# A change to a kernel

A Trainium2 kernel in Tile for eight cores. Each change is traced through the code before it is run; then its result is given, and at the end why.

## The inputs

From the reference program:

~~~python
D_MODEL = 1024
BATCH = 1
SEQ = 512
DEPTH = 2
LRU_WIDTH = D_MODEL // 2
LRU_BLOCKS = 8
LRU_BLOCK = LRU_WIDTH // LRU_BLOCKS
CONV_WIDTH = 4
LRU_C = 8.0
RET_HEADS = 8
RET_DIM = 64
RET_WIDTH = RET_HEADS * RET_DIM
RET_CHUNK = 128
RET_THETA = 10000.0
AB_IN = 2 * LRU_WIDTH + 4 * RET_WIDTH
AB_OUT = LRU_WIDTH + RET_WIDTH
NSA_HEADS = 16
NSA_KV_GROUPS = 4
NSA_HEAD_DIM = 64
NSA_REP = NSA_HEADS // NSA_KV_GROUPS
KV_WIDTH = NSA_KV_GROUPS * NSA_HEAD_DIM
CMP_LEN = 32
CMP_STRIDE = 16
SLC_LEN = 64
SLC_TOPK = 16
WINDOW = 512
NSA_QBLOCK = 32
ROPE_THETA = 500000.0
ROT_DIM = NSA_HEAD_DIM // 4
NSA_IN = NSA_HEADS * NSA_HEAD_DIM + 6 * KV_WIDTH + 3 * NSA_HEADS
FFN_HIDDEN = ((8 * D_MODEL // 3 + 255) // 256) * 256
EPS = 1e-6
NEG = -1e30
BIG = 1e30
N_EVEN = (DEPTH + 1) // 2
N_ODD = DEPTH // 2
kernel_name = 'hybrid_rglru_retention_nsa'
~~~

The reference program's inputs, by name, type and shape, before any split over the cores:

~~~text
x: bfloat16 [1, 512, 1024]
attn_norm: bfloat16 [2, 1024]
ab_w_in: bfloat16 [1, 1024, 3072]
conv_w: bfloat16 [1, 4, 512]
conv_b: bfloat16 [1, 512]
gate_a_w: bfloat16 [1, 8, 64, 64]
gate_a_b: bfloat16 [1, 512]
gate_x_w: bfloat16 [1, 8, 64, 64]
gate_x_b: bfloat16 [1, 512]
lru_lambda: bfloat16 [1, 512]
ab_w_out: bfloat16 [1, 1024, 1024]
nsa_w_in: bfloat16 [1, 1024, 2608]
cmp_pe_k: bfloat16 [1, 32, 64]
cmp_k_w1: bfloat16 [1, 2048, 64]
cmp_k_w2: bfloat16 [1, 64, 64]
cmp_pe_v: bfloat16 [1, 32, 64]
cmp_v_w1: bfloat16 [1, 2048, 64]
cmp_v_w2: bfloat16 [1, 64, 64]
nsa_w_out: bfloat16 [1, 1024, 1024]
ffn_norm: bfloat16 [2, 1024]
ffn_w1: bfloat16 [2, 1024, 2816]
ffn_w3: bfloat16 [2, 1024, 2816]
ffn_w2: bfloat16 [2, 2816, 1024]
final_norm: bfloat16 [1024]
~~~

## The kernel

This version passes the check below. Parts that the changes do not touch are left out, as marked.

~~~python
import math
import numpy as np
import ml_dtypes
import concourse.bass as bass
from concourse import mybir
BF = mybir.dt.bfloat16
F32 = mybir.dt.float32
AF = mybir.ActivationFunctionType
OP = mybir.AluOpType
AX = mybir.AxisListType
GROUP = [list(range(8))]
EPS = 1e-6
BIGNEG = -float(2.0 ** 100)
CORES = ("core_a", "core_b", "hbm")
def input_shard_spec():
    return {
        "x": (None, CORES, None),
        "conv_w": (None, None, CORES),
        "conv_b": (None, CORES),
        "gate_a_w": (None, CORES, None, None),
        "gate_a_b": (None, CORES),
        "gate_x_w": (None, CORES, None, None),
# ... lines 23 to 27 left out
def _bf(a):
    return np.ascontiguousarray(a).astype(ml_dtypes.bfloat16)
def _tables():
    t = {}
    t["ident"] = np.eye(128)
    k = np.arange(128)[:, None]
    q = np.arange(128)[None, :]
# ... lines 35 to 65 left out
    t["q31"] = np.repeat(q31, 2, 1)
    names = ["ident", "rcos", "rsin", "rperm", "ncos", "nsin", "nperm", "mask", "maskc", "q31"]
    cols, off = {}, 0
    for n in names:
        cols[n] = (off, t[n].shape[1])
        off += t[n].shape[1]
    big = np.concatenate([t[n] for n in names], 1)
    dec = np.zeros((8, 128, 512))
    for h in range(8):
        lg = math.log1p(-(2.0 ** (-5.0 - h)))
        d = np.arange(512)[None, :] - np.arange(128)[:, None]
        dec[h] = np.where(d >= 0, np.exp(np.maximum(d, 0) * lg), 0.0)
    return cols, _bf(big), _bf(dec.reshape(8 * 128, 512))
def kernel(tc, ins, outs):
    nc = tc.nc
    cols, big_np, dec_np = _tables()
    big_d = nc.inline_tensor(big_np, name="const_tables")
    dec_d = nc.inline_tensor(dec_np, name="const_decay")
    nbig = big_np.shape[1]
    out = outs[0]
    def gate(dma, after):
        tc.add_manual_dep(dma.ins, after.ins.name,
                          mybir.DependencyInfo(mybir.DependencyClass.Sync, mybir.DependencyReason.DATA),
                          reason="pace weight loads")
    from contextlib import ExitStack
    with ExitStack() as st:
        W = st.enter_context(tc.sbuf_pool(name="weights", bufs=1))
        T = st.enter_context(tc.sbuf_pool(name="work", bufs=1))
        T2 = st.enter_context(tc.sbuf_pool(name="work2", bufs=2))
        st.enter_context(tc.manual_schedule(engines={mybir.EngineType.Activation, mybir.EngineType.SP, mybir.EngineType.DVE}))
        pid = nc.sync.partition_id()
        xm = T.tile([64, 1024], BF, name="xm")
        nc.sync.dma_start(out=xm[:], in_=ins["x"][0])
        gain_r = W.tile([40, 128], BF, name="gain_r")
        nc.scalar.dma_start(out=gain_r[0:16], in_=ins["attn_norm"].rearrange("l (k p) -> (l k) p", p=128))
        big = W.tile([128, nbig], BF, name="big")
        nc.sync.dma_start(out=big[:, 0:128], in_=big_d[:, 0:128])
        nab = cols["rperm"][0] + 128
        def tab(n):
            o, w = cols[n]
            return big[:, o:o + w]
        ident = tab("ident")
        small = W.tile([128, 16], BF, name="small")
        nc.vector.memset(small[:], 0.0)
        gw = W.tile([128, 128], BF, name="gw")
        nc.vector.memset(gw[:], 0.0)
        nc.scalar.dma_start(out=small[64:128, 6:7], in_=ins["lru_lambda"].rearrange("o c -> c o"), allow_slow_non_contiguous=True)
        wab = W.tile([128, 8, 384], BF, name="wab")
        dec = W.tile([128, 512], BF, name="dec")
        pe_r = W.tile([32, 128], BF, name="pe_r")
        order = [1, 0, 2, 3, 5, 4]
        def load_wab(i):
            eng, p_ = nc.sync, pid
            return eng.dma_start(
                out=wab[:, :, i * 64:(i + 1) * 64],
                in_=ins["ab_w_in"][0, :, bass.ds(p_ * 64 + order[i] * 512, 64)].rearrange("(k p) c -> p k c", p=128))
# ... lines 122 to 129 left out
        def load_late():
            r = [nc.sync.dma_start(out=big[:, 128:nab], in_=big_d[:, 128:nab]), load_wab(5), load_wab(4)]
            r.append(nc.sync.dma_start(out=dec[:], in_=dec_d[bass.ds(pid * 128, 128), :]))
            nc.sync.dma_start(out=gain_r[16:32], in_=ins["ffn_norm"].rearrange("l (k p) -> (l k) p", p=128))
            nc.sync.dma_start(out=gain_r[32:40], in_=ins["final_norm"].rearrange("(k p) -> k p", p=128))
            nc.sync.dma_start(out=pe_r[:, 0:64], in_=ins["cmp_pe_k"][0])
            nc.sync.dma_start(out=pe_r[:, 64:128], in_=ins["cmp_pe_v"][0])
            return r
        ones = W.tile([128, 128], BF, name="ones")
        nc.vector.memset(ones[:], 1.0)
        avg = W.tile([128, 128], BF, name="avg")
        nc.vector.memset(avg[:], 1.0 / 1024)
        ones_f = W.tile([128, 1], F32, name="ones_f")
        nc.vector.memset(ones_f[:], 1.0)
        eps = W.tile([128, 1], F32, name="eps")
        nc.vector.memset(eps[:], EPS)
        avgf = W.tile([128, 1], F32, name="avgf")
        nc.vector.memset(avgf[:], 1.0 / 128)
        avg64 = W.tile([128, 128], BF, name="avg64")
        nc.vector.memset(avg64[:], 1.0 / 64)
        wos, w1, w3 = {}, {}, {}
        w2 = W.tile([128, 8, 3, 1024], BF, name="w2")
        w2s = [w2, w2]
        wn = W.tile([128, 8, 518], BF, name="wn")
        c1 = W.tile([128, 32, 128], BF, name="c1")
        c2k = W.tile([128, 128], BF, name="c2k")
        nc.vector.memset(c1[:], 0.0)
        nc.vector.memset(c2k[:], 0.0)
        c2v = W.tile([128, 64], BF, name="c2v")
        nc.vector.memset(c2v[:], 0.0)
        hid2 = W.tile([128, 8, 64], BF, name="hid2")
        nc.gpsimd.memset(hid2[:], 0.0)
        def load_wo():
            r = []
            wo = wos[0] = W.tile([128, 8, 1024], BF, tag="wo", name="wo")
            for q in range(4):
                for half in range(2):
                    r.append(nc.sync.dma_start(
                        out=wo[half * 64:half * 64 + 64, 2 * q:2 * q + 2],
                        in_=ins["ab_w_out"][0, half * 512 + q * 128:half * 512 + q * 128 + 128, :].rearrange("(r p) n -> p r n", p=64)))
            return r
        def load_w13(l):
            w1[l] = W.tile([128, 8, 352], BF, tag="w1", name="w1")
            w3[l] = W.tile([128, 8, 352], BF, tag="w3", name="w3")
            return [nc.sync.dma_start(out=w[l][:, 4 * h:4 * h + 4], in_=ins[n][l, 512 * h:512 * h + 512].rearrange("(k p) f -> p k f", p=128))
                    for h in range(2) for w, n in ((w1, "ffn_w1"), (w3, "ffn_w3"))]
        def load_w2(l, j, lo=0, hi=8):
            kk = 96 if j == 2 else 128
            return [nc.sync.dma_start(out=w2s[l][0:kk, c, j], in_=ins["ffn_w2"][l, c * 352 + j * 128:c * 352 + j * 128 + kk, :]) for c in range(lo, hi)]
        src_n = ins["nsa_w_in"][0]
        def re_n(a):
            return a.rearrange("(k p) c -> p k c", p=128)
        def load_wn(js):
            r = []
            g64 = (pid // 2) * 64
            for i, j in ((128, 2), (192, 4), (256, 0), (320, 1), (384, 3), (448, 5)):
                if i in js:
                    r.append(nc.sync.dma_start(out=wn[:, :, i:i + 64], in_=re_n(src_n[:, bass.ds(g64 + (1024 + j * 256), 64)])))
            return r
        def load_wq():
            return [nc.sync.dma_start(out=wn[:, :, 0:128], in_=re_n(src_n[:, bass.ds(pid * 128, 128)])),
                    nc.sync.dma_start(out=wn[:, :, 512:518], in_=re_n(src_n[:, bass.ds(pid * 6 + 2560, 6)]), allow_slow_non_contiguous=True)]
        ntr = cols["mask"][0]
        def load_ntab(i):
            a, b = ((nab, ntr), (ntr, nbig))[i]
            return [nc.sync.dma_start(out=big[:, a:b], in_=big_d[:, a:b])]
        def load_cmp():
            r = []
            for h in range(2):
                r.append(nc.sync.dma_start(out=c1[0:64, 16 * h:16 * h + 16, 0:64], in_=ins["cmp_k_w1"][0, 1024 * h:1024 * h + 1024].rearrange("(l d) e -> d l e", d=64)))
                r.append(nc.sync.dma_start(out=c1[64:128, 16 * h:16 * h + 16, 64:128], in_=ins["cmp_v_w1"][0, 1024 * h:1024 * h + 1024].rearrange("(l d) e -> d l e", d=64)))
            r.append(nc.sync.dma_start(out=c2k[0:64, 0:64], in_=ins["cmp_k_w2"][0]))
            r.append(nc.sync.dma_start(out=c2v[64:128, :], in_=ins["cmp_v_w2"][0]))
            return r
        def load_wno():
            wno = wos[1] = W.tile([128, 8, 1024], BF, tag="wo", name="wno")
            return [nc.sync.dma_start(out=wno[:, 2 * i:2 * i + 2], in_=ins["nsa_w_out"][0, 256 * i:256 * i + 256].rearrange("(r p) n -> p r n", p=128)) for i in range(4)]
        def paced(mm, load):
            for d in load():
                gate(d, mm)
        def prime(func):
            d = T2.tile([1, 1], F32, tag="prime", name="prime")
            nc.scalar.activation(d[:], ones_f[0:1], func)
        def load_wno():
            wno = wos[1] = W.tile([128, 8, 1024], BF, tag="wo", name="wno")
            return [nc.sync.dma_start(out=wno[:, 4 * i:4 * i + 4], in_=ins["nsa_w_out"][0, 512 * i:512 * i + 512].rearrange("(r p) n -> p r n", p=128)) for i in range(2)]
        qq = W.tile([128, 2, 512], BF, name="qq")
        kk = W.tile([128, 2, 512], BF, name="kk")
        kvc = W.tile([128, 512], BF, name="kvc")
        va = W.tile([128, 4, 2, 65], BF, name="va")
        kcp = W.tile([128, 128], BF, name="kcp")
        ge = W.tile([128, 128], BF, name="ge")
        vca = W.tile([128, 65], BF, name="vca")
        gt = W.tile([128, 4, 6], F32, name="gt")
        for t in (qq, kk):
            nc.gpsimd.memset(t[64:128], 0.0)
        pc = W.tile([128, 8, 128], BF, name="pc")
# ... lines 227 to 231 left out
        nc.gpsimd.memset(va[:], 1.0)
        hT = T.tile([128, 8, 64], F32, name="hT")
        gT = W.tile([128, 40], F32, name="gT")
        def bcast_t(ap):
            return ap.unsqueeze(2).to_broadcast([128, 8, 64])
        def bcast_k(ap):
            return ap.unsqueeze(1).to_broadcast([128, 8, 64])
        last = {}
        def warm(P, src, n):
            ps = P.tile([128, 512], F32, tag="m", bufs=4, name="warm")
            for i in range(n):
                nc.tensor.matmul(ps[:, 0:src.shape[-1]], ident, src, start=True, stop=True)
        def gather(P, gi, produce, late=None, early=None):
            hall = [T.tile([128, 2, 8, 64], BF, tag=f"hall{i}", bufs=2, name=f"hall{i}") for i in range(4)]
            rall = T.tile([128, 8, 64], F32, tag="rall", bufs=2, name="rall")
            rtall = T.tile([128, 8], F32, tag="rtall", bufs=2, name="rtall")
            dsts = hall + [rall] + ([rtall] if gi < 2 else [])
            with tc.collective(replica_groups=GROUP, shared_outs=[t[:] for t in dsts], sems=len(dsts)) as cc:
                ps = P.tile([128, 65], F32, tag="S", bufs=3, name="nrm")
                incs = []
                sqs = []
                def stat(q):
                    for k in range(2):
                        nc.tensor.matmul(ps[:, 0:64], avg[:], sqs[q][:, k], start=(q == 0 and k == 0), stop=(q == 3 and k == 1), skip_group_check=True)
                    if gi < 2:
                        for t in range(2):
                            for k in range(2):
                                nc.tensor.matmul(ps[t * 64:t * 64 + 64, 64:65], sqs[q][:, k], avg[:, 0:1], start=False, stop=(q == 3 and k == 1), skip_group_check=True)
                for q in range(4):
                    a, b = 2 * q, 2 * q + 2
                    O = produce(q)
                    if q:
                        stat(q - 1)
                    if gi == 0:
                        nc.vector.tensor_copy(hT[:, a:b], O)
                    else:
                        nc.vector.tensor_tensor(hT[:, a:b], hT[:, a:b], O, OP.add)
                    hb = T.tile([128, 2, 64], BF, tag=f"hb{q}", name=f"hb{q}")
                    nc.vector.tensor_tensor(hb[:], hT[:, a:b], gT[:, gi * 8 + a:gi * 8 + b].unsqueeze(2).to_broadcast([128, 2, 64]), OP.mult)
                    incs.append(cc.remote_dma_broadcast_einops(hall[q][:], hb[:], remote_sem=cc.sems[q], repeat="R p k f -> S p k R f"))
                    sq = T.tile([128, 2, 64], BF, tag=f"sq{q}", name=f"sq{q}")
                    nc.scalar.activation(sq[:], hT[:, a:b], AF.Square)
                    sqs.append(sq)
                cc.wait_inc(cc.sems[0], incs[0], acquire=[hall[0][:]])
                if early:
                    early(hall)
                stat(3)
                w = 65 if gi < 2 else 64
                std = T.tile([128, 65], F32, tag="std", name="std")
                nc.scalar.activation(std[:, 0:w], ps[:, 0:w], AF.Sqrt, bias=eps[:])
                rstd = T.tile([128, 65], F32, tag="rstd", name="rstd")
                rec = nc.vector.reciprocal(rstd[:, 0:w], std[:, 0:w])
                if late:
                    paced(rec, late)
                incs.append(cc.remote_dma_broadcast_einops(rall[:], rstd[:, 0:64], remote_sem=cc.sems[4], repeat="R p f -> S p R f"))
                if gi < 2:
                    incs.append(cc.remote_dma_broadcast_einops(rtall[:].unsqueeze(2), rstd[:, 64:65], remote_sem=cc.sems[5], repeat="R p f -> S p R f"))
                if gi == 0:
                    warm(P, hb[:].rearrange("p k t -> p (k t)"), 14)
                for i, t in list(enumerate(dsts))[1:]:
                    cc.wait_inc(cc.sems[i], incs[i], acquire=[t[:]])
            last["rt"] = rtall
            return hall, rall[:].rearrange("p a b -> p (a b)")
        def hk(hall, k):
            return hall[k // 2][:, k % 2]
        def tok_scale():
            rt = T.tile([128, 4], F32, tag="rt", bufs=2, name="rt")
            for i in range(2):
                nc.vector.tensor_copy(rt[i * 64:i * 64 + 64], last["rt"][i * 64:i * 64 + 64, i::2])
            return rt
        def alltoall(dst, src):
            with tc.collective(replica_groups=GROUP, shared_outs=[dst[:]], sems=1) as cc:
                (recv,) = cc.sems
                inc = cc.remote_dma_broadcast_einops(dst[:], src[:], remote_sem=recv, rearrange="R p S f -> S p R f")
                cc.wait_inc(recv, inc, acquire=[dst[:]])
        class Ffn:
            chunks = ((0, 128), (1, 128), (2, 96))
            def __init__(self, P, l):
                self.P, self.l, self.AB = P, l, {}
            def mms(self, hall, j, ks):
                if j not in self.AB:
                    self.AB[j] = [self.P.tile([128, 512], F32, tag="m", bufs=4, name=n) for n in "AB"]
                m = self.chunks[j][1]
                for ps, w in zip(self.AB[j], (w1[self.l], w3[self.l])):
                    for k in ks:
                        nc.tensor.matmul(ps[0:m, :], w[:, k, j * 128:j * 128 + m], hk(hall, k), start=(k == 0), stop=(k == 7))
            def early(self, hall):
                self.mms(hall, 0, range(2))
                self.mms(hall, 1, range(2))
        def ffn(P, f, hall, rall, pace={}):
            l = f.l
            prime(AF.Silu)
            hrs = [T.tile([128, 8, 64], BF, tag=f"hr{j}", bufs=2, name=f"hr{j}") for j in range(3)]
            with tc.collective(replica_groups=GROUP, shared_outs=[t[:] for t in hrs], sems=3) as cc:
                incs = []
                for j, m in f.chunks:
                    f.mms(hall, j, range(2, 8) if j < 2 else range(8))
                    A, B = f.AB[j]
                    s1 = T2.tile([128, 512], F32, tag="s1", name="s1")
                    nc.vector.tensor_tensor(s1[0:m], A[0:m, :], rall[0:m], OP.mult)
                    s2 = T2.tile([128, 512], F32, tag="silu", name="silu")
                    nc.scalar.activation(s2[0:m], s1[0:m], AF.Silu)
                    nc.vector.tensor_tensor(s2[0:m], s2[0:m], rall[0:m], OP.mult)
                    hid = hid2 if j == 2 else T.tile([128, 8, 64], BF, tag=f"hid{j}", name=f"hid{j}")
                    op = nc.vector.tensor_tensor(hid[0:m].rearrange("p s t -> p (s t)"), s2[0:m], B[0:m, :], OP.mult)
                    if ("hid", j) in pace:
                        paced(op, pace["hid", j])
                    incs.append(cc.remote_dma_broadcast_einops(hrs[j][:], hid[:], remote_sem=cc.sems[j], rearrange="R p S f -> S p R f"))
                prime(AF.Sqrt)
                for j in range(3):
                    cc.wait_inc(cc.sems[j], incs[j], acquire=[hrs[j][:]])
            O = [P.tile([128, 4, 64], F32, tag="S", bufs=3, name=f"O{i}") for i in range(2)]
            def mm2(j, kk, ms):
                for m in ms:
                    for c in range(8):
                        mm = nc.tensor.matmul(O[m // 4][:, m % 4], w2s[l][0:kk, c, j, m * 128:m * 128 + 128], hrs[j][0:kk, c],
                                              start=(j == 0 and c == 0 and m % 4 == 0), stop=(j == 2 and c == 7), skip_group_check=True)
            def produce(q):
                if q == 0:
                    mm2(0, 128, range(8))
                    mm2(1, 128, range(8))
                mm2(2, 96, range(2 * q, 2 * q + 2))
                return O[q // 2][:, 2 * q % 4:2 * q % 4 + 2]
            return produce
        def out_proj(P, recv, w, load=None):
            O = [P.tile([128, 4, 64], F32, tag="S", bufs=3, name=f"O{i}") for i in range(2)]
            def produce(q):
                for m in range(2 * q, 2 * q + 2):
                    for c in range(8):
                        nc.tensor.matmul(O[m // 4][:, m % 4], w[:, c, m * 128:m * 128 + 128], recv[:, c, :], start=(c == 0), stop=(c == 7))
                return O[q // 2][:, 2 * q % 4:2 * q % 4 + 2]
            return produce
        prime(AF.Sqrt)
        with tc.psum_pool(name="p0", bufs=1) as P:
            gp = P.tile([128, 40], BF, tag="m", bufs=4, name="gp")
            nc.tensor.transpose(gp[:, 0:16], gain_r[0:16], ident[0:16, 0:16])
            nc.vector.tensor_copy(gT[:, 0:16], gp[:, 0:16])
            def produce(q):
                xT = P.tile([128, 2, 64], BF, tag="m", bufs=4, name=f"xT{q}")
                for k in range(2):
                    nc.tensor.transpose(xT[:, k], xm[:, (2 * q + k) * 128:(2 * q + k) * 128 + 128], ident[0:64, 0:64])
                return xT[:]
            hall, rall = gather(P, 0, produce, lambda: load_late() + load_wo() + load_w13(0) + load_w2(0, 0, 0, 5))
        sm = W.tile([128, 12], F32, name="sm")
        lam = slice(64, 128)
        nlam, alam, e1, l1, sp, cneg, cpos = (sm[lam, i:i + 1] for i in range(7))
        hb = sm[:, 7:8]
        sf = W.tile([128, 16], F32, name="sf")
        nc.vector.tensor_copy(sf[:], small[:])
        nc.vector.tensor_scalar(hb, sf[:, 5:6], 0.5, None, OP.mult)
        nc.vector.tensor_scalar(nlam, small[lam, 6:7], -1.0, None, OP.mult)
        nc.vector.tensor_tensor(alam, nlam, small[lam, 6:7], OP.min)
# ... lines 384 to 387 left out
        dg = W.tile([128, 4, 128], BF, name="dg")
        for k in range(4):
            nc.gpsimd.tensor_scalar(dg[:, k], ident, sf[:, k:k + 1], None, OP.mult)
        abr = T.tile([128, 8, 64], BF, tag="rcv", name="rcv")
        with tc.psum_pool(name="pab", bufs=1) as P, tc.sbuf_pool(name="ab", bufs=1) as B:
            xyp = B.tile([128, 516], BF, name="xyp")
            nc.gpsimd.memset(xyp[:, 0:3], 0.0)
            xc = B.tile([128, 512], BF, name="xc")
            nc.gpsimd.memset(xc[:], 0.0)
            pA = P.tile([128, 512], F32, name="pA")
            pB = P.tile([128, 512], F32, name="pB")
            pC = P.tile([128, 512], F32, name="pC")
            pV = P.tile([128, 4, 64], F32, name="pV")
            def proj(i, ps, ks=range(8)):
                for k in ks:
                    nc.tensor.matmul(ps[:], wab[:, k, i * 128:i * 128 + 128], hk(hall, k), start=(k == 0), stop=(k == 7))
            sr = B.tile([128, 512], F32, name="sr")
            nc.gpsimd.tensor_tensor(sr[:], tab("rsin"), rall, OP.mult)
# ... lines 406 to 409 left out
            cr = B.tile([128, 512], F32, name="cr")
            nc.vector.tensor_tensor(cr[:], tab("rcos"), rall, OP.mult)
            wvm = W.tile([128, 8], F32, name="wvm")
            nc.vector.tensor_reduce(wvm[:], wab[:, :, 320:384], AX.X, OP.add)
            nc.vector.tensor_scalar(wvm[:], wvm[:], 1.0 / 64, None, OP.mult)
            wv = W.tile([128, 8, 64], BF, name="wv")
            nc.gpsimd.tensor_tensor(wv[:], wab[:, :, 320:384], wvm[:].unsqueeze(2).to_broadcast([128, 8, 64]), OP.subtract)
            proj(1, pB, range(2, 8))
            t1 = B.tile([128, 512], BF, name="t1")
            nc.vector.tensor_tensor(t1[:], pB[:], cr[:], OP.mult)
            t2 = B.tile([128, 512], BF, name="t2")
            nc.vector.tensor_tensor(t2[:], pB[:], sr[:], OP.mult)
            pD = P.tile([128, 512], F32, tag="s2", name="pD")
# ... lines 423 to 426 left out
            pG = P.tile([128, 512], F32, tag="s2", name="pG")
# ... lines 428 to 433 left out
            pR = P.tile([128, 512], F32, tag="s0", name="pR")
            nc.tensor.matmul(pR[:], ident, t1[:], start=True, stop=False)
            nc.tensor.matmul(pR[:], tab("rperm"), t2[:], start=False, stop=True)
            th = B.tile([128, 512], F32, name="th")
            nc.scalar.activation(th[:], pG[:], AF.Tanh, bias=hb, scale=0.5)
            qr = B.tile([64, 512], BF, name="qr")
            kr = B.tile([64, 512], BF, name="kr")
            gs = B.tile([64, 512], F32, name="gs")
# ... lines 442 to 444 left out
            tt = B.tile([128, 512], F32, name="tt")[64:128]
            nc.scalar.activation(tt[:], th[64:128], AF.Tanh, bias=cpos, scale=cpos)
            nc.vector.tensor_scalar(tt[:], tt[:], 0.0, None, OP.max)
            thg = B.tile([64, 512], F32, name="thg")
            nc.scalar.activation(thg[:], gs[:], AF.Tanh, scale=0.5)
            aa = B.tile([64, 512], F32, name="aa")
            nc.scalar.activation(aa[:], th[64:128], AF.Exp, bias=cneg, scale=cneg)
            prime(AF.Sqrt)
            n1 = B.tile([64, 512], F32, name="n1")
            nc.scalar.activation(n1[:], tt[:], AF.Sqrt, scale=0.25)
            ix = B.tile([64, 512], F32, name="ix")
            nc.gpsimd.tensor_scalar(ix[:], th[0:64], 1.0, None, OP.add)
            nc.gpsimd.tensor_tensor(ix[:], ix[:], xc[0:64], OP.mult)
            pO = P.tile([128, 4, 64], F32, name="pO")
            vb = B.tile([128, 4, 64], BF, name="vb")
            sds = []
            for J in range(4):
# ... lines 462 to 466 left out
                pS = P.tile([128, 512], F32, tag=f"s{(J + 1) % 3}", name="pS")
                nc.tensor.matmul(pS[:, 0:n], kr[:, J * 128:J * 128 + 128], qr[:, J * 128:512], start=True, stop=True)
                sd = B.tile([128, n], BF, name=f"sd{J}")
# ... lines 470 to 475 left out
            osq = B.tile([128, 4, 64], F32, name="osq")
# ... lines 477 to 481 left out
            gv = B.tile([128, 4], F32, name="gv")
# ... lines 483 to 485 left out
            gel = B.tile([64, 512], BF, name="gel")
# ... lines 487 to 490 left out
            on = B.tile([128, 4, 64], BF, name="on")
            nc.vector.tensor_tensor(on[:], pO[:], gv[:].unsqueeze(2).to_broadcast([128, 4, 64]), OP.mult)
            pT = P.tile([64, 512], BF, tag="s2", name="pT")
            for b in range(4):
                nc.tensor.transpose(pT[:, b * 128:b * 128 + 128], on[:, b], ident)
            pW = P.tile([128, 512], F32, tag="s1", name="pW")
            for i in range(10):
                nc.tensor.matmul(pW[:, 0:256], ident, on[:].rearrange("p a b -> p (a b)"), start=True, stop=True)
            hh = B.tile([64, 512], F32, name="hh")
            nc.vector.tensor_tensor_scan(hh[:], aa[:], ix[:], 0.0, OP.mult, OP.add)
            ab = B.tile([128, 8, 64], BF, name="ab")
            nc.vector.tensor_tensor(ab[64:128].rearrange("p a b -> p (a b)"), pT[:], sg[:], OP.mult)
            fin = nc.vector.tensor_tensor(ab[0:64].rearrange("p a b -> p (a b)"), hh[:], gel[:], OP.mult)
            paced(fin, lambda: load_w2(0, 0, 5, 8))
            alltoall(abr, ab)
            gp2 = P.tile([128, 40], BF, tag="s0", name="gp2")
            nc.tensor.transpose(gp2[:], gain_r[:], ident[0:40, 0:40])
            nc.vector.tensor_copy(gT[:, 16:40], gp2[:, 16:40])
        P = st.enter_context(tc.psum_pool(name="main", bufs=1))
        f0 = Ffn(P, 0)
        hall, rall = gather(P, 2, out_proj(P, abr, wos[0]), lambda: load_w2(0, 1) + load_w2(0, 2, 0, 2), f0.early)
# ... lines 512 to 515 left out
        def bank(n):
            return P.tile([128, 512], F32, tag="m", bufs=4, name=n)
        pnsa = {}
        def nproj(hall, n, ks):
            if n not in pnsa:
                pnsa[n] = bank(n)
            c = {"pQ": 0, "pK": 128, "pKV": 256}[n]
            for k in ks:
                nc.tensor.matmul(pnsa[n][:], wn[:, k, c:c + 128], hk(hall, k), start=(k == 0), stop=(k == 7))
        def nsa_early(hall):
            nproj(hall, "pQ", range(2))
            nproj(hall, "pK", range(2))
        hall, rall = gather(P, 1, prod, lambda: load_wn((256, 320)) + load_cmp() + load_wn((384, 448)) + load_ntab(1) + load_wno() + load_w13(1) + load_w2(1, 0) + load_w2(1, 1, 0, 4), nsa_early)
        prime(AF.Exp)
        orc = T.tile([128, 8, 64], BF, tag="rcv", name="rcv")
        with tc.sbuf_pool(name="nsa", bufs=1) as B:
            if True:
                cr = B.tile([128, 512], F32, name="ncr")
                nc.vector.tensor_tensor(cr[:], tab("ncos"), rall, OP.mult)
                sr = B.tile([128, 512], F32, name="nsr")
                nc.gpsimd.tensor_tensor(sr[:], tab("nsin"), rall, OP.mult)
                rt = tok_scale()
                rth = B.tile([128, 4], F32, name="rth")
                nc.vector.tensor_scalar(rth[:], rt[:], 0.5, None, OP.mult)
                pQ, pK = pnsa["pQ"], pnsa["pK"]
                def rot_mul(src):
                    a1 = B.tile([128, 512], BF, tag="a1", bufs=2, name="a1")
                    a2 = B.tile([128, 512], BF, tag="a2", bufs=2, name="a2")
                    nc.vector.tensor_tensor(a1[:], src[:], cr[:], OP.mult)
                    nc.vector.tensor_tensor(a2[:], src[:], sr[:], OP.mult)
                    return a1, a2
                def rot_add(a, dst, sc):
                    pp = P.tile([128, 512], F32, tag="S", bufs=3, name="rp")
                    nc.tensor.matmul(pp[:], ident, a[0][:], start=True, stop=False)
                    nc.tensor.matmul(pp[:], tab("nperm"), a[1][:], start=False, stop=True)
                    for h in range(2):
                        nc.scalar.activation(dst[0:64, h], pp[64 * h:64 * h + 64, :], AF.Copy, scale=sc)
                nproj(hall, "pQ", range(2, 8))
                aq = rot_mul(pQ)
                nproj(hall, "pK", range(2, 8))
                ak = rot_mul(pK)
                nproj(hall, "pKV", range(4))
                rot_add(aq, qq, 0.125)
                nproj(hall, "pKV", range(4, 6))
                rot_add(ak, kk, 1.0)
                nproj(hall, "pKV", range(6, 8))
                pKV, pCb = pnsa["pKV"], bank("pCb")
                nc.vector.tensor_tensor(kvc[:], pKV[:], rall, OP.mult)
                def values_in(b):
                    pv = P.tile([128, 134], F32, tag="S", bufs=3, name="pv")
                    for k in range(8):
                        nc.tensor.matmul(pv[:], hk(hall, k)[:, 2 * b:2 * b + 2, :].rearrange("p a t -> p (a t)"), wn[:, k, 384:518], start=(k == 0), stop=(k == 7))
                    nc.scalar.activation(va[:, b, :, 0:64], pv[:, 0:128].rearrange("p (a c) -> p a c", a=2), AF.Copy, scale=rt[:, b:b + 1])
                    nc.scalar.activation(gt[:, b], pv[:, 128:134], AF.Tanh, scale=rth[:, b:b + 1])
                    if b == 3:
                        nc.gpsimd.tensor_scalar(gt[:], gt[:], 0.5, 0.5, OP.mult, OP.add)
                        nc.gpsimd.tensor_tensor(gt[:, 0, 0:6:3], gt[:, 0, 0:6:3], tab("q31"), OP.mult)
                y, z, cb = (B.tile([128, w_], F32, name=n_) for n_, w_ in (("cy", 31), ("cz", 31), ("cb", 1)))
                k1, k2 = (B.tile([128, 31], BF, name=n_) for n_ in ("k1", "k2"))
                peT = B.tile([128, 32], BF, name="peT")
                pCm, pKc, pVc, pKp, pBias = (pCb[:, a_:b_] for a_, b_ in ((0, 31), (64, 95), (128, 192), (192, 223), (256, 257)))
                def cmp_a():
                    pT = P.tile([128, 32], BF, tag="S", bufs=3, name="pT")
                    nc.tensor.transpose(pT[:], pe_r[:], ident[0:32, 0:32])
                    nc.vector.tensor_copy(peT[:], pT[:])
                    for l in range(32):
                        nc.tensor.matmul(pCm, c1[:, l], kvc[:, l:l + 481:16], start=(l == 0), stop=(l == 31))
                    for l in range(32):
                        nc.tensor.matmul(pBias, c1[:, l], peT[:, l:l + 1], start=(l == 0), stop=(l == 31))
                def cmp_b():
                    nc.vector.tensor_copy(cb[:], pBias)
                    nc.scalar.activation(y[:], pCm, AF.Identity, bias=cb[:])
                    nc.gpsimd.tensor_tensor(z[:], y[:], y[:], OP.mult)
                    nc.gpsimd.tensor_scalar(z[:], z[:], 0.044715, 1.0, OP.mult, OP.add)
                    nc.gpsimd.tensor_tensor(z[:], z[:], y[:], OP.mult)
                    nc.gpsimd.tensor_scalar(y[:], y[:], 0.5, None, OP.mult)
                def cmp_c():
                    nc.scalar.activation(z[:], z[:], AF.Tanh, scale=math.sqrt(2.0 / math.pi))
                    nc.gpsimd.tensor_scalar(z[:], z[:], 1.0, None, OP.add)
                    nc.gpsimd.tensor_tensor(ge[:, 0:31], z[:], y[:], OP.mult)
                def cmp_m():
                    nc.tensor.matmul(pKc, c2k[:], ge[:, 0:31], start=True, stop=True)
                    nc.tensor.matmul(pVc, ge[:], c2v[:], start=True, stop=True)
                def cmp_d():
                    nc.vector.tensor_tensor(k1[:], pKc, tab("ncos")[:, 31:512:16], OP.mult)
                    nc.vector.tensor_tensor(k2[:], pKc, tab("nsin")[:, 31:512:16], OP.mult)
                    nc.vector.tensor_copy(vca[:, 0:64], pVc)
                def cmp_n():
                    nc.tensor.matmul(pKp, ident, k1[:], start=True, stop=False)
                    nc.tensor.matmul(pKp, tab("nperm"), k2[:], start=False, stop=True)
                def cmp_e():
                    nc.vector.tensor_copy(kcp[:, 0:31], pKp)
                nmc = B.tile([128, 8], F32, name="nmc")
                ec = B.tile([128, 8, 31], F32, name="ec")
                ptc = B.tile([128, 8, 128], BF, name="ptc")
                cs = {}
                def cat_a():
                    pSc = cs["S"] = P.tile([128, 8, 31], F32, tag="S", bufs=3, name="pSc")
                    for h in range(2):
                        for I in range(4):
                            i = h * 4 + I
                            nc.tensor.matmul(pSc[:, i], qq[:, h, I * 128:I * 128 + 128], kcp[:, 0:31], start=True, stop=False)
                            nc.tensor.matmul(pSc[:, i], ident, tab("maskc")[:, I * 31:I * 31 + 31], start=False, stop=True)
                    nc.vector.tensor_reduce(nmc[:], pSc[:], AX.X, OP.max, negate=True)
                    nc.vector.tensor_tensor(ec[:], pSc[:], nmc[:].unsqueeze(2).to_broadcast([128, 8, 31]), OP.add)
                    nc.scalar.activation(pc[:, :, 0:31], ec[:], AF.Exp)
                def cat_b():
                    pTc = P.tile([128, 8, 128], BF, tag="S", bufs=3, name="pTc")
                    for i in range(8):
                        nc.tensor.transpose(pTc[:, i], pc[:, i], ident)
                    nc.scalar.activation(ptc[:, 0:4], pTc[:, 0:4], AF.Copy)
                    nc.vector.tensor_copy(ptc[:, 4:8], pTc[:, 4:8])
                def cat_c():
                    for h in range(2):
                        for I in range(4):
                            nc.tensor.matmul(acc_at(I, h * 3), ptc[:, h * 4 + I], vca[:], start=True, stop=True)
                acc = [None] * 4
                def acc_at(I, i):
                    if acc[I] is None:
                        acc[I] = bank(f"acc{I}")
                    return acc[I][:, i * 65:i * 65 + 65]
                turned = P.tile([128, 2, 4, 128], BF, name="turned")
                ps_, pts = {}, {}
                base = (0, 1, 3, 6)
                def score(u, I):
                    h, br = u // 2, u % 2
                    n = (I + 1) * 128
                    pS = P.tile([128, 512], F32, tag="S", bufs=3, name="pSx")
                    nc.tensor.matmul(pS[:, 0:n], qq[:, h, I * 128:I * 128 + 128], kk[:, br, 0:n], start=True, stop=False)
                    nc.tensor.matmul(pS[:, n - 128:n], ident, tab("mask"), start=False, stop=True)
                    nm = B.tile([128, 1], F32, tag="nm", bufs=8, name="nm")
                    nc.vector.tensor_reduce(nm[:], pS[:, 0:n], AX.X, OP.max, negate=True)
                    pb = ps_[u, I] = B.tile([128, n], BF, tag=f"pb{I}", bufs=2, name=f"pb{I}")
                    nc.scalar.activation(pb[:], pS[:, 0:n], AF.Exp, bias=nm[:])
                def turn(u, g):
                    if u not in pts:
                        pts[u] = B.tile([128, 10, 128], BF, tag="pt", bufs=3, name="pt")
                    blocks = [(I, J) for I in ((0, 1), (2,), (3,))[g] for J in range(I + 1)]
                    pt = turned[:, (3 * u + g) % 2]
                    for i, (I, J) in enumerate(blocks):
                        nc.tensor.transpose(pt[:, i], ps_[u, I][:, J * 128:J * 128 + 128], ident)
                    n, o = len(blocks), base[blocks[0][0]]
                    if g < 2:
                        nc.vector.tensor_copy(pts[u][:, o:o + n], pt[:, 0:n])
                    else:
                        nc.scalar.activation(pts[u][:, o:o + n], pt[:, 0:n], AF.Copy)
                def value(u, I):
                    h, br = u // 2, u % 2
                    for J in range(I + 1):
                        nc.tensor.matmul(acc_at(I, h * 3 + 1 + br), pts[u][:, base[I] + J], va[:, J, br], start=(J == 0), stop=(J == I))
                plan = {}
                def at(step, f, *args):
                    plan.setdefault(step, []).append(lambda: f(*args))
                for u in range(4):
                    for I in range(4):
                        at(4 * u + I, score, u, I)
                    for g, d in ((0, 4), (1, 5), (2, 6)):
                        at(4 * u + d, turn, u, g)
                    for I, d in ((0, 6), (1, 6), (2, 7), (3, 8)):
                        at(13 if (u, I) == (0, 3) else 4 * u + d, value, u, I)
                for b in range(4):
                    at(b, values_in, b)
                for i, f in ((2, cmp_a), (4, cmp_b), (6, cmp_c), (8, cmp_m), (9, cmp_d), (11, cmp_n), (12, cmp_e), (13, cat_a), (16, cat_b), (17, cat_c)):
                    at(i, f)
                for step in sorted(plan):
                    for f in plan[step]:
                        f()
                oT = B.tile([128, 8, 64], BF, name="oT")
                for I in range(4):
                    rl = B.tile([128, 6], F32, tag="rl", bufs=2, name="rl")
                    nc.vector.reciprocal(rl[:], acc[I][:, 64:64 + 65 * 6:65])
                    nc.vector.tensor_tensor(rl[:], rl[:], gt[:, I], OP.mult)
                    ot = B.tile([128, 3, 2, 64], BF, tag="ot", bufs=2, name="ot")
                    nc.vector.tensor_tensor(ot[:].rearrange("p b h d -> p h b d"),
                                            acc[I][:, 0:390].rearrange("p (h b d) -> p h b d", h=2, b=3)[:, :, :, 0:64],
                                            rl[:].rearrange("p (h b) -> p h b", h=2).unsqueeze(3).to_broadcast([128, 2, 3, 64]), OP.mult)
                    pOT = P.tile([128, 128], F32, tag="S", bufs=3, name="pOT")
                    for b in range(3):
                        nc.tensor.matmul(pOT[:], ot[:, b].rearrange("p h d -> p (h d)"), ident, start=(b == 0), stop=(b == 2))
                    if I < 3:
                        for b in range(3):
                            nc.tensor.transpose(turned[:, I % 2, b], ot[:, b].rearrange("p h d -> p (h d)"), ident)
                    nc.scalar.activation(oT[:, 2 * I:2 * I + 2].rearrange("p a b -> p (a b)"), pOT[:], AF.Copy)
                prime(AF.Sqrt)
                alltoall(orc, oT)
        f1 = Ffn(P, 1)
        hall, rall = gather(P, 3, out_proj(P, orc, wos[1]), lambda: load_w2(1, 1, 4, 8) + load_w2(1, 2), f1.early)
        if True:
            prod = ffn(P, f1, hall, rall)
            pF = P.tile([128, 4, 128], BF, tag="m", bufs=4, name="pF")
            sqs, hgs = [], []
            Os = [prod(q) for q in range(4)]
            ps = P.tile([128, 1], F32, tag="S", bufs=3, name="nrm")
            for q in range(4):
                a, b = 2 * q, 2 * q + 2
                nc.vector.tensor_tensor(hT[:, a:b], hT[:, a:b], Os[q], OP.add)
                sq = T.tile([128, 2, 64], BF, tag=f"sq{q}", name=f"sq{q}")
                nc.scalar.activation(sq[:], hT[:, a:b], AF.Square)
                hg = T.tile([128, 2, 64], BF, tag=f"hb{q}", name=f"hb{q}")
                nc.gpsimd.tensor_tensor(hg[:], hT[:, a:b], gT[:, 32 + a:32 + b].unsqueeze(2).to_broadcast([128, 2, 64]), OP.mult)
                hf = q // 2
                for t in range(2):
                    for k in range(2):
                        nc.tensor.matmul(ps[t * 64:t * 64 + 64], sq[:, k], avg[:, 0:1], start=(q == 0 and k == 0), stop=(q == 3 and k == 1), skip_group_check=True)
                for k in range(2):
                    nc.tensor.transpose(pF[hf * 64:hf * 64 + 64, 2 * (q % 2) + k], hg[:, k], ident)
            rstd = T.tile([128, 1], F32, name="rstdf")
            nc.scalar.activation(rstd[:], ps[:], AF.Sqrt, bias=eps[:])
            nc.vector.reciprocal(rstd[:], rstd[:])
            ofs = [T.tile([128, 256], BF, name=f"of{i}") for i in range(2)]
            oalls = [T.tile([128, 8, 256], BF, name=f"oall{i}") for i in range(2)]
# ... lines 727 to 733 left out
            for i in range(2):
                for hf in range(2):
                    eng = nc.sync if hf == 0 else nc.scalar
                    eng.dma_start(out=out[0, :, hf * 512 + i * 256:hf * 512 + i * 256 + 256].rearrange("(r t) c -> t r c", t=64),
                                  in_=oalls[i][hf * 64:hf * 64 + 64])
~~~

## The check

Each version is built for the chip and then run in the instruction-level simulator with its race detector on. The run must end, and the outputs must be finite and agree with the reference within bounds. A version can fail by a data race, a semaphore race, a deadlock, NaN or inf, wrong values, a read of memory that it has not written, or a refusal by the build. The simulator fills memory that was never written with NaN and refuses most reads of bytes that still belong to an earlier tile. Tile gives a tile its slot at its first write; tiles of one tag take their slots in the order in which the code first writes them, while other ready work may be reordered; a deadlock over slots is found when the kernel is built.

## Change 1, to the kernel above

~~~diff
--- before.py
+++ after.py
@@ -92,7 +92,7 @@
         W = st.enter_context(tc.sbuf_pool(name="weights", bufs=1))
         T = st.enter_context(tc.sbuf_pool(name="work", bufs=1))
         T2 = st.enter_context(tc.sbuf_pool(name="work2", bufs=2))
-        st.enter_context(tc.manual_schedule(engines={mybir.EngineType.Activation, mybir.EngineType.SP, mybir.EngineType.DVE}))
+        st.enter_context(tc.manual_schedule(engines={mybir.EngineType.Activation, mybir.EngineType.SP, mybir.EngineType.DVE, mybir.EngineType.PE}))
         pid = nc.sync.partition_id()
         xm = T.tile([64, 1024], BF, name="xm")
         nc.sync.dma_start(out=xm[:], in_=ins["x"][0])
@@ -240,17 +240,21 @@
         def warm(P, src, n):
             ps = P.tile([128, 512], F32, tag="m", bufs=4, name="warm")
             for i in range(n):
-                nc.tensor.matmul(ps[:, 0:src.shape[-1]], ident, src, start=True, stop=True)
+                mm = nc.tensor.matmul(ps[:, 0:src.shape[-1]], ident, src, start=True, stop=True)
+            return mm
         def gather(P, gi, produce, late=None, early=None):
             hall = [T.tile([128, 2, 8, 64], BF, tag=f"hall{i}", bufs=2, name=f"hall{i}") for i in range(4)]
             rall = T.tile([128, 8, 64], F32, tag="rall", bufs=2, name="rall")
             rtall = T.tile([128, 8], F32, tag="rtall", bufs=2, name="rtall")
             dsts = hall + [rall] + ([rtall] if gi < 2 else [])
             with tc.collective(replica_groups=GROUP, shared_outs=[t[:] for t in dsts], sems=len(dsts)) as cc:
-                ps = P.tile([128, 65], F32, tag="S", bufs=3, name="nrm")
+                ps = None
                 incs = []
                 sqs = []
                 def stat(q):
+                    nonlocal ps
+                    if q == 0:
+                        ps = P.tile([128, 65], F32, tag="S", bufs=3, name="nrm")
                     for k in range(2):
                         nc.tensor.matmul(ps[:, 0:64], avg[:], sqs[q][:, k], start=(q == 0 and k == 0), stop=(q == 3 and k == 1), skip_group_check=True)
                     if gi < 2:
@@ -281,13 +285,13 @@
                 nc.scalar.activation(std[:, 0:w], ps[:, 0:w], AF.Sqrt, bias=eps[:])
                 rstd = T.tile([128, 65], F32, tag="rstd", name="rstd")
                 rec = nc.vector.reciprocal(rstd[:, 0:w], std[:, 0:w])
-                if late:
+                if late and gi:
                     paced(rec, late)
                 incs.append(cc.remote_dma_broadcast_einops(rall[:], rstd[:, 0:64], remote_sem=cc.sems[4], repeat="R p f -> S p R f"))
                 if gi < 2:
                     incs.append(cc.remote_dma_broadcast_einops(rtall[:].unsqueeze(2), rstd[:, 64:65], remote_sem=cc.sems[5], repeat="R p f -> S p R f"))
                 if gi == 0:
-                    warm(P, hb[:].rearrange("p k t -> p (k t)"), 14)
+                    paced(warm(P, hb[:].rearrange("p k t -> p (k t)"), 14), late)
                 for i, t in list(enumerate(dsts))[1:]:
                     cc.wait_inc(cc.sems[i], incs[i], acquire=[t[:]])
             last["rt"] = rtall
@@ -340,26 +344,29 @@
                 prime(AF.Sqrt)
                 for j in range(3):
                     cc.wait_inc(cc.sems[j], incs[j], acquire=[hrs[j][:]])
-            O = [P.tile([128, 4, 64], F32, tag="S", bufs=3, name=f"O{i}") for i in range(2)]
+            O = quarters(P)
             def mm2(j, kk, ms):
                 for m in ms:
                     for c in range(8):
-                        mm = nc.tensor.matmul(O[m // 4][:, m % 4], w2s[l][0:kk, c, j, m * 128:m * 128 + 128], hrs[j][0:kk, c],
-                                              start=(j == 0 and c == 0 and m % 4 == 0), stop=(j == 2 and c == 7), skip_group_check=True)
+                        mm = nc.tensor.matmul(O[m // 2][:, m % 2], w2s[l][0:kk, c, j, m * 128:m * 128 + 128], hrs[j][0:kk, c],
+                                              start=(j == 0 and c == 0 and m % 2 == 0), stop=(j == 2 and c == 7), skip_group_check=True)
             def produce(q):
                 if q == 0:
                     mm2(0, 128, range(8))
                     mm2(1, 128, range(8))
                 mm2(2, 96, range(2 * q, 2 * q + 2))
-                return O[q // 2][:, 2 * q % 4:2 * q % 4 + 2]
+                return O[q][:]
             return produce
+        def quarters(P):
+            return [P.tile([128, 2, 64], F32, tag="S", bufs=3, name=f"O{i}") for i in range(3)] + [
+                P.tile([128, 2, 64], F32, tag="turned", bufs=1, name="O3")]
         def out_proj(P, recv, w, load=None):
-            O = [P.tile([128, 4, 64], F32, tag="S", bufs=3, name=f"O{i}") for i in range(2)]
+            O = quarters(P)
             def produce(q):
                 for m in range(2 * q, 2 * q + 2):
                     for c in range(8):
-                        nc.tensor.matmul(O[m // 4][:, m % 4], w[:, c, m * 128:m * 128 + 128], recv[:, c, :], start=(c == 0), stop=(c == 7))
-                return O[q // 2][:, 2 * q % 4:2 * q % 4 + 2]
+                        nc.tensor.matmul(O[m // 2][:, m % 2], w[:, c, m * 128:m * 128 + 128], recv[:, c, :], start=(c == 0), stop=(c == 7))
+                return O[q][:]
             return produce
         prime(AF.Sqrt)
         with tc.psum_pool(name="p0", bufs=1) as P:
@@ -554,9 +561,9 @@
                 aq = rot_mul(pQ)
                 nproj(hall, "pK", range(2, 8))
                 ak = rot_mul(pK)
-                nproj(hall, "pKV", range(4))
+                nproj(hall, "pKV", range(2))
                 rot_add(aq, qq, 0.125)
-                nproj(hall, "pKV", range(4, 6))
+                nproj(hall, "pKV", range(2, 6))
                 rot_add(ak, kk, 1.0)
                 nproj(hall, "pKV", range(6, 8))
                 pKV, pCb = pnsa["pKV"], bank("pCb")
@@ -634,7 +641,7 @@
                     if acc[I] is None:
                         acc[I] = bank(f"acc{I}")
                     return acc[I][:, i * 65:i * 65 + 65]
-                turned = P.tile([128, 2, 4, 128], BF, name="turned")
+                turned = P.tile([128, 2, 4, 128], BF, tag="turned", bufs=1, name="turned")
                 ps_, pts = {}, {}
                 base = (0, 1, 3, 6)
                 def score(u, I):
@@ -672,7 +679,7 @@
                     for g, d in ((0, 4), (1, 5), (2, 6)):
                         at(4 * u + d, turn, u, g)
                     for I, d in ((0, 6), (1, 6), (2, 7), (3, 8)):
-                        at(13 if (u, I) == (0, 3) else 4 * u + d, value, u, I)
+                        at(13 if I == 3 and u < 2 else 4 * u + d, value, u, I)
                 for b in range(4):
                     at(b, values_in, b)
                 for i, f in ((2, cmp_a), (4, cmp_b), (6, cmp_c), (8, cmp_m), (9, cmp_d), (11, cmp_n), (12, cmp_e), (13, cat_a), (16, cat_b), (17, cat_c)):
@@ -692,9 +699,9 @@
                     pOT = P.tile([128, 128], F32, tag="S", bufs=3, name="pOT")
                     for b in range(3):
                         nc.tensor.matmul(pOT[:], ot[:, b].rearrange("p h d -> p (h d)"), ident, start=(b == 0), stop=(b == 2))
-                    if I < 3:
-                        for b in range(3):
-                            nc.tensor.transpose(turned[:, I % 2, b], ot[:, b].rearrange("p h d -> p (h d)"), ident)
+                    pW = P.tile([128, 384], F32, tag="S", bufs=3, name="pW")
+                    for i in range(3):
+                        nc.tensor.matmul(pW[:], ident, ot[:].rearrange("p b h d -> p (b h d)"), start=True, stop=True)
                     nc.scalar.activation(oT[:, 2 * I:2 * I + 2].rearrange("p a b -> p (a b)"), pOT[:], AF.Copy)
                 prime(AF.Sqrt)
                 alltoall(orc, oT)
@@ -705,10 +712,11 @@
             pF = P.tile([128, 4, 128], BF, tag="m", bufs=4, name="pF")
             sqs, hgs = [], []
             Os = [prod(q) for q in range(4)]
-            ps = P.tile([128, 1], F32, tag="S", bufs=3, name="nrm")
             for q in range(4):
                 a, b = 2 * q, 2 * q + 2
                 nc.vector.tensor_tensor(hT[:, a:b], hT[:, a:b], Os[q], OP.add)
+                if q == 0:
+                    ps = P.tile([128, 1], F32, tag="S", bufs=3, name="nrm")
                 sq = T.tile([128, 2, 64], BF, tag=f"sq{q}", name=f"sq{q}")
                 nc.scalar.activation(sq[:], hT[:, a:b], AF.Square)
                 hg = T.tile([128, 2, 64], BF, tag=f"hb{q}", name=f"hb{q}")
~~~

### Trace

1. Hunks, in the diff's order.
(a) `EngineType.PE` joins the `manual_schedule` set, so PE joins ACT, SP and DVE there. This touches order only.
(b) `warm` returns its last matmul as `mm`.
(c) `gather`: `ps` starts as `None` and is made in `stat` at `q == 0` (PSUM tag "S", 3 slots).
(d) For `gi == 0`, the late loads are gated on the last warm matmul rather than on `rec`.
(e) `ffn` and `out_proj`: two [128,4,64] tiles become four [128,2,64] tiles. O0 to O2 are in "S", O3 in "turned" (1 slot). The start rule becomes `m % 2 == 0`.
(f) The `pKV` projection is split 0-1, 2-5, 6-7 instead of 0-3, 4-5, 6-7.
(g) `turned` gets an explicit tag with one slot.
(h) `value(1, 3)` moves from step 12 to step 13.
(i) The tail transposes into `turned` give way to three matmuls into a new "S" tile `pW`.
(j) The final `ps` tile is made after the first add.

2. PSUM total for pool "main": "m" 4 + "S" 3 + "turned" 1 = 8 banks. `turned` is 2·4·128·2 = 2048 bytes, one bank, and O3 is 512 bytes in the same slot. p0 calls neither `quarters` nor `turned`, so it keeps 4 + 3. The total fits the 8 banks exactly.

3. Taking (a) as code order on PE, can a slot wait stop it for ever? A hang needs a first write whose slot is freed only by an access placed behind that write, or dependent on it. Each tag is walked in code order for this.

4. "S" in `gather(P, 2, out_proj...)`. First writes: O0 at q=0; O1 at q=1; `nrm` at q=1 through `stat(q - 1)`; O2 at q=2. The fourth needs O0's slot. Its last reader is the DVE add `nc.vector.tensor_tensor(hT[:, a:b], hT[:, a:b], O, OP.add)` of q=0, which depends only on matmuls already issued. O3 is first written at q=3 in an empty "turned" slot. Had `nrm` been placed before O0, O2 would still have found O0 free. No stall without end.

5. "S" in `gather(P, 1, prod...)`. At q=0, `mm2(0, 128, range(8))` writes O0, O1, O2 and O3, filling all three "S" slots. `nrm` comes at `stat(0)`, after `produce(1)`. It waits for the q=0 add, which needs `mm2(2, 96, range(0, 2))`, issued in `produce(0)`. That is ahead of `nrm` on PE, so the wait ends. Gather 3 repeats step 4.

6. The final block: `Os = [prod(q) for q in range(4)]` fills O0 to O2 and O3. `nrm` is first written by the q=0 statistic matmul, after the q=0 add that reads O0. The wait ends; `ps` is assigned before its first use in that same trip.

7. Do the accumulation bits survive the new tile split? In `ffn`, m=0 c=0 j=0 starts O0. By the Trainium skill's PSUM page, that clears the whole bank on the written quadrants, so m=1 finds clear bits and overwrites, and j=1 and j=2 add. m=2 starts O1, and m=6 starts O3. In `out_proj` every m starts at c=0, and m=1's start clears m=0's bits after m=0's sum is complete; the data stay. The ranges agree: `produce(q)` writes m=2q and 2q+1, giving O[q][:, 0] and O[q][:, 1], shape [128,2,64], equal to `hT[:, a:b]`. In `nrm`, column 64 still follows the k=0 start of `stat(0)`.

8. Names: `nonlocal ps` binds the local of `gather`. `stat(0)` runs at q=1, before the Sqrt that reads `ps`. `quarters` is defined after `ffn` but before any call of it.

9. Hunk (d). The gate is from `warm`'s last matmul to the SP loads. That matmul needs `hb` of q=3, a "m" slot and `ident`. The "m" tiles before it are `gp` and `xT0` to `xT3`, each read by a DVE copy written earlier. Nothing PE does up to there waits for those loads; weights are first used after the gather. The `rall` and `rtall` sends now precede the loads in code. This gate ends on every core.

10. `early(hall)` stands before `stat(3)`, so PE in order may stall for `hall[0]` from all cores. Every core sends its quarter 0 at q=0, before its own wait, and that send needs no data of this gather from another core. No cross-core cycle.

11. "m" in the attention part: `pQ`, `pK`, `pKV`, `pCb`, then acc0 and acc1 at step 6, acc2 at 7, acc3 later. acc0 to acc2 reuse `pQ`, `pK`, `pKV`, whose last readers are `rot_mul` and the `kvc` product. acc3 needs `pCb`, last read by `cmp_e` at step 12. At step 13 `value(0, 3)` comes first, behind `cmp_e`. Before the change `value(1, 3)` stood at step 12 ahead of `cmp_e`; hunk (h) puts it after. `pts` has 3 slots: u=0 and u=1 live to step 13, u=2 starts at 12, u=3 at 16. At most three are live.

12. "S" inside the plan: `pSx`, `pv`, `pT`, `pSc` and `pTc` are each read to the end in their own function. `rp` likewise. `pb{I}` has two slots; at step 8 `score(2, 0)` and `turn(1, 0)` hold u=1 and u=2, and u=0 ended at step 4.

13. "turned": gather 1's O3 ends at the add of q=3; `turned` starts at step 4 and its last copy is `turn(3, 2)` at step 18. Gather 3's O3 follows. Does anything still use `turned` after that? The tail transposes are gone, so no.

14. `pW`: 384·4 = 1536 bytes, one bank. Its moving operand is `ot`, 384 columns, wholly written by the DVE product over b, h and d. With `pOT` two "S" tiles are live. `pW` has no reader, so no value depends on it.

15. `pKV`: k=0 starts, k=7 stops, all eight chunks appear once; the `rp` matmuls between go to another bank.

16. Pool pab also goes in order on PE. In the printed lines s1 holds `pS` J=0, J=3, then `pW`; s2 holds `pD`, `pG`, `pS` J=1, `pT`; s0 holds `pR`, `pS` J=2, `gp2`. `pG`'s printed reader `th` precedes J=1. Some readers are in the left-out lines, as is part of `ffn`'s pacing; those cannot be closed here.

17. Weighing: the riskiest access is the fourth "S" tile of each O group, `nrm` in gather 1 and the final block. It is closed by the q=0 add standing ahead of it and needing only earlier matmuls. acc3 is closed by step 13 following `cmp_e`. No printed line yields a fault. The remaining risk is a slot cycle in the unseen pab lines under fixed PE order. The forecast is a pass.

Verdict before the run: it passes the check (chance of passing: 86 in 100).

### Result

The version passed the check.

## Why change 1 passed

A near version deadlocked:

~~~text
concourse.bass_interp.DeadlockException: Deadlock detected!
Tile acc3_1383 (needed by I-1384, InstMatmult from kernel.py::672) is waiting for a slot of tag 'm' of pool 'main' (bufs=4); all of that tag's slots are held by acc0_1302, acc1_1304, acc2_1317, pCb_1115.
If the tiles on a line above must be live at the same time, raise bufs= for their tag or give some of them another tag.
Core 0, ins I-1385, InstMatmult from kernel.py::672 deadlocked waiting for instruction I-1384, InstMatmult from kernel.py::672 to start in instruction I-1385
Core 0, ins I-1386, InstMatmult from kernel.py::672 deadlocked waiting for instruction I-1385, InstMatmult from kernel.py::672 to start in instruction I-1386
[cut]
~~~

From that version to this one:

~~~diff
--- before.py
+++ after.py
@@ -680,5 +680,5 @@
                         at(4 * u + d, turn, u, g)
                     for I, d in ((0, 6), (1, 6), (2, 7), (3, 8)):
-                        at(13 if (u, I) == (0, 3) else 4 * u + d, value, u, I)
+                        at(13 if I == 3 and u < 2 else 4 * u + d, value, u, I)
                 for b in range(4):
                     at(b, values_in, b)
~~~

The place most likely to break is the first write of `acc3`. `acc0`, `acc1` and `acc2` hold three of the four "m" slots and `pCb` holds the fourth, until `cmp_e` reads `pKp` on DVE. The line `at(13 if I == 3 and u < 2 else 4 * u + d, value, u, I)` puts both early writers of `acc3` at step 13, after `cmp_e` at step 12.

With `(u, I) == (0, 3)` instead, `value(1, 3)` runs at 4 + 8 = 12. Step 12 then reads `value(1, 3)`, `turn(2, 0)`, `score(3, 0)`, `cmp_e`. PE keeps code order, so the transposes and score matmuls stand behind the waiting matmul. DVE keeps code order too, so `cmp_e` stands behind the copy of `turn` and the reduce of `score`, which need that PE work. The slot is never freed.

The near version's message names `acc3_1383` waiting, held by `acc0_1302`, `acc1_1304`, `acc2_1317` and `pCb_1115`, with I-1385 behind I-1384. That I-1384 is `value(1, 3)` is likely; the printed part does not name `u` or the DVE half.

The kernel before the change has the `(0, 3)` line and passes: PE was not in its `manual_schedule` set, so ready PE work could be moved ahead. The rule comes from Tile's slot behaviour, the code and the message.

On a chip. No chip run of this version is shown, and a pass in the simulator leaves that open.

The trace in hindsight. The forecast was right. Step 11 decided it: it found that `acc3` needs the slot of `pCb` and that `value(1, 3)` stood ahead of `cmp_e` before the step moved to 13. It stopped short of the cycle, leaving out that `cmp_e` also queues on DVE behind `turn(2, 0)` and `score(3, 0)`.

Recounted: steps 12 and 13 of the plan, three live `pts` tiles, 8 banks, 1536 bytes for `pW`.

Step 16 rested on left-out lines of pool "pab". The pass settles that no slot cycle arises there under fixed PE order, and none in "S" or "turned". Step 17 put the `nrm` slots first; no run shown fails there.

To carry over. When an engine is put into fixed code order, list for each tile's first write which slot it waits for, and check that each access to the tile that holds that slot, together with everything ahead of that access on its own ordered engine, needs nothing issued behind the waiting write.
